# A change to a kernel

A Trainium2 kernel in raw Bass. Each change is traced through the code before it is run; then its result is given, and at the end why.

## The inputs

From the reference program:

~~~python
D_MODEL = 2048
BATCH = 1
SEQ = 512
DEPTH = 1
CHUNK = 64
MEM_LEN = 256
EPS = 1e-6
GDN_HEAD_DIM = 128
GDN_WIDTH = D_MODEL // 2
GDN_HEADS = GDN_WIDTH // GDN_HEAD_DIM
CONV_WIDTH = 4
S5_WIDTH = D_MODEL // 2
S5_GROUP = 16
S5_GROUPS = S5_WIDTH // S5_GROUP
S5_STATE = 64
XA_HEADS = 4
XA_WIDTH = D_MODEL // 2
XA_HEAD_DIM = XA_WIDTH // XA_HEADS
N_BRANCHES = 3
IN_SPLITS = (3 * GDN_WIDTH, GDN_WIDTH, GDN_HEADS, GDN_HEADS, S5_WIDTH, S5_WIDTH, XA_WIDTH, XA_WIDTH, N_BRANCHES * D_MODEL)
kernel_name = 'hybrid_gdn_s5_memxattn_block'
_drawn_inputs = setup_inputs
def setup_inputs(seed: int = 0) -> dict:
    key = jax.random.key(seed)
    ks = jax.random.split(key, 28)
    f32 = jnp.float32
    L, G, P = DEPTH, S5_GROUPS, S5_STATE
    def nrm(k, shape, scale):
        return jax.random.normal(k, shape, f32) * scale
    in_width = sum(IN_SPLITS)
    dt = jnp.exp(jax.random.uniform(ks[6], (L, GDN_HEADS), f32, math.log(1e-3), math.log(1e-1)))
    n_idx = jnp.arange(P, dtype=f32)
    return {
        'x': nrm(ks[0], (BATCH, SEQ, D_MODEL), 1.0),
        'mem': nrm(ks[1], (BATCH, MEM_LEN, D_MODEL), 1.0),
        'norm_g': 1.0 + nrm(ks[2], (L, D_MODEL), 0.02),
        'w_in': nrm(ks[3], (L, D_MODEL, in_width), D_MODEL ** -0.5),
        'conv_w': nrm(ks[4], (L, CONV_WIDTH, 3 * GDN_WIDTH), CONV_WIDTH ** -0.5),
        'gdn_a_log': jnp.log(jax.random.uniform(ks[5], (L, GDN_HEADS), f32, 1.0, 16.0)),
        'gdn_dt_bias': dt + jnp.log(-jnp.expm1(-dt)),
        'gdn_norm_g': 1.0 + nrm(ks[7], (L, GDN_HEAD_DIM), 0.02),
        's5_lambda_re': -0.5 + nrm(ks[8], (L, G, P), 0.01),
        's5_lambda_im': math.pi * n_idx + nrm(ks[9], (L, G, P), 0.01),
        's5_log_dt': jax.random.uniform(ks[10], (L, G), f32, math.log(1e-3), math.log(1e-1)),
        's5_b_re': nrm(ks[11], (L, G, P, S5_GROUP), (2 * S5_GROUP) ** -0.5),
        's5_b_im': nrm(ks[12], (L, G, P, S5_GROUP), (2 * S5_GROUP) ** -0.5),
        's5_c_re': nrm(ks[13], (L, G, S5_GROUP, P), (2 * P) ** -0.5),
        's5_c_im': nrm(ks[14], (L, G, S5_GROUP, P), (2 * P) ** -0.5),
        's5_d': nrm(ks[15], (L, S5_WIDTH), 1.0),
        's5_w_glu': nrm(ks[16], (L, S5_WIDTH, 2 * S5_WIDTH), S5_WIDTH ** -0.5),
        'mem_norm_g': 1.0 + nrm(ks[17], (L, D_MODEL), 0.02),
        'w_kv_mem': nrm(ks[18], (L, D_MODEL, 2 * XA_WIDTH), D_MODEL ** -0.5),
        'w_br_a': nrm(ks[19], (L, GDN_WIDTH, D_MODEL), GDN_WIDTH ** -0.5),
        'w_br_b': nrm(ks[20], (L, S5_WIDTH, D_MODEL), S5_WIDTH ** -0.5),
        'w_br_c': nrm(ks[21], (L, XA_WIDTH, D_MODEL), XA_WIDTH ** -0.5),
        'w_out': nrm(ks[22], (L, D_MODEL, D_MODEL), D_MODEL ** -0.5),
        'final_g': 1.0 + nrm(ks[23], (D_MODEL,), 0.02),
    }
def setup_inputs(seed=0):
    import zlib
    import numpy as np
    out = dict(_drawn_inputs(seed))
    spreads = {}
    factors = {'norm_g': 5.057,
     'gdn_norm_g': 31.615,
     's5_lambda_re': 64.0,
     's5_lambda_im': 64.0,
     's5_log_dt': 64.0,
     's5_b_re': 64.0,
     's5_b_im': 64.0,
     's5_c_re': 64.0,
     's5_c_im': 64.0,
     'mem_norm_g': 8.0,
     'final_g': 8.274}
    for name, (base, spread) in spreads.items():
        noise = np.random.default_rng([zlib.crc32(name.encode()), seed]).standard_normal(out[name].shape)
        drawn = base * np.exp(spread * noise) if base else spread * noise
        out[name] = __import__('jax').numpy.asarray(drawn.astype(out[name].dtype))
    for name, factor in factors.items():
        out[name] = (out[name] * factor).astype(out[name].dtype)
    return out
~~~

## The kernel

This version passes the check below. Parts that the changes do not touch are left out, as marked.

~~~python
from contextlib import ExitStack
import numpy as np
import concourse.bass as bass
from concourse import mybir
F32 = mybir.dt.float32
F32R = mybir.dt.float32r
ALU = mybir.AluOpType
ACT = mybir.ActivationFunctionType
AX_X = mybir.AxisListType.X
P = 128
S = 512
D = 2048
# ... lines 13 to 15 left out
KW = W // P
MEM = 256
MT = MEM // P
HEADS = 8
# ... lines 20 to 61 left out
def count(j, first, per):
    return j[0] * per + (first + per * j[1])
# ... lines 64 to 73 left out
def build(nc, x, mem, norm_g, w_in, conv_w, a_log, dt_bias, gdn_g, lam_re, lam_im, log_dt, b_re, b_im,
          c_re, c_im, s5_d, w_glu, mem_g, w_kv, w_a, w_b, w_c, w_out, final_g, consts, out):
    with ExitStack() as ctx:
# ... lines 77 to 164 left out
            k.du = sb(area, "du", [NT, P])
# ... lines 166 to 203 left out
        with ExitStack() as area:
# ... lines 205 to 209 left out
            with ExitStack() as b:
# ... lines 211 to 216 left out
                with ExitStack() as a:
                    k.yst = sb(a, "yst", [KW, S])
# ... lines 219 to 259 left out
        k.kq, k.pm, k.lm, k.qkt, k.lt_s = \
            sems("kq", "pm", "lm", "qkt", "lt_s")
# ... lines 262 to 275 left out
        k.y_in, k.y_act, k.y_hi, k.y_lo, k.sig = \
            sems("y_in", "y_act", "y_hi", "y_lo", "sig")
# ... lines 278 to 306 left out
B_MIX = B_XA + 8 * XH
PER = 10
B_GT = B_MIX + PER * HEADS
B_GLU = B_GT + KD
# ... lines 311 to 334 left out
def split_hi(k, act, w0, per=0, j=(0, 0), halves=(0, 1)):
    slot = w0 % 2
    for half in halves:
        c = slice(half * 1024, (half + 1) * 1024)
        wait(act, k.w_in_half[2 * slot + half], count(j, 16 * (w0 // 2 + 1), 8 * per))
        wait(act, k.w_used, count(j, 2 * w0 + half - 3, 2 * per))
        act.activation(k.wh[slot][:, c], k.raw[slot][:, c], ACT.Copy).then_inc(k.w_hi, 1)
def split_lo(k, dve, w0, per=0, j=(0, 0), halves=(0, 1)):
    slot = w0 % 2
    for half in halves:
        c = slice(half * 1024, (half + 1) * 1024)
        wait(dve, k.w_hi, count(j, 2 * w0 + half + 1, 2 * per))
        dve.tensor_tensor(k.wl[slot][:, c], k.raw[slot][:, c], k.wh[slot][:, c].bitcast(F32),
                          ALU.subtract).then_inc(k.w_lo, 1)
# ... lines 349 to 367 left out
def sync_program(k, sp):
# ... lines 369 to 433 left out
    def gate_loads(i, *ts):
        for t in ts:
            load_fm(k, sp, B_GT + t, 2, (i, 0), k.w_in, count((i, 0), G0 + (4 * HEADS + t) * P, 2 * P))
# ... lines 437 to 465 left out
def pool_program(k, pool):
# ... lines 467 to 482 left out
    def mixer(j, l):
# ... lines 484 to 516 left out
        def masks():
            wait_apart(k, pool, k.dec, count(j, 2, 2))
            pool.tensor_tensor(k.dl[:, :, :], k.dl[:, :, :],
                               k.mat["strict"].unsqueeze(1).to_broadcast([P, NT, P]), ALU.mult).then_inc(k.pm, 1)
            wait_apart(k, pool, k.pm, count(j, 1, 4))
            wait_apart(k, pool, k.rn, count(j, 8, 8))
            pool.tensor_tensor(k.dl[:, :, :], k.dl[:, :, :],
                               k.hk[:, 2, :].unsqueeze(2).to_broadcast([P, NT, P]), ALU.mult).then_inc(k.pm, 1)
            pool.tensor_tensor(k.du[:, :, :], k.du[:, :, :],
                               k.mat["upper"].unsqueeze(1).to_broadcast([P, NT, P]), ALU.mult).then_inc(k.pm, 1)
        def decayed_queries():
            wait_apart(k, pool, k.silu, count(j, 1, 3))
            wait_apart(k, pool, k.er_s, count(j, 1, 1))
            pool.tensor_tensor(k.qd[:, :, :], k.qc[:, :].rearrange("p (n c) -> p n c", n=NT), k.er[:, :, :],
                               ALU.mult).then_inc(k.pm, 1)
# ... lines 532 to 561 left out
    pool.dma_start(k.yst[:, :, :], k.y_d.rearrange("(t p) s -> p t s", p=P)).then_inc(k.y_in, 16)
# ... lines 563 to 610 left out
def tensor_program(k, pe):
# ... lines 612 to 737 left out
    def values(j):
        pe.wait_ge(k.silu, count(j, 3, 3))
        wait(pe, k.og, count(j, 0, 2))
        for n in range(NT):
            mm = pe.transpose(ps[2][:, n * P:(n + 1) * P], k.vc[:, n * P:(n + 1) * P], ident)
        mm.then_inc(k.vtr, 1)
    def keys(j):
        pe.wait_ge(k.silu, count(j, 2, 3))
        wait(pe, k.oroot, count(j, 0, 1))
        for n in range(NT):
            mm = pe.transpose(ps[6][:, n * P:(n + 1) * P], k.kc[:, n * P:(n + 1) * P], ident)
        mm.then_inc(k.ktr, 1)
# ... lines 750 to 783 left out
    def pairs_x(j):
        wait_apart(k, pe, k.lt_s, count(j, 2, 2))
# ... lines 786 to 828 left out
    def chunk_output(j, n):
# ... lines 830 to 833 left out
        if n == 0:
            pe.wait_ge(k.pm, count(j, 4, 4))
# ... lines 836 to 868 left out
    def mixer(a, j, l, blocks=PER):
# ... lines 870 to 902 left out
        if j: keys(j)
        until(25)
        if j: values(j)
# ... lines 906 to 1026 left out
def scalar_program(k, act):
# ... lines 1028 to 1040 left out
    for t, (gain, hi, _) in enumerate(memory_tiles(k)):
        if t in (9, 14):
            split_hi(k, act, B_XA, halves=[t // 12])
# ... lines 1044 to 1059 left out
    def x_tiles(first, last):
        for t, (gain, hi, _) in list(enumerate(normed_tiles(k)))[first:last]:
# ... lines 1062 to 1105 left out
    def attention(a, j):
        for b in range(8):
            if a: split_hi(k, act, B_XA + b + 1, 8, a)
            if j and b < 2: at_exp(j, 2 * b); at_exp(j, 2 * b + 1)
            if a: at_out(a, b)
    def first_attention(a):
        split_hi(k, act, B_XA + 1, 8, a)
        memory_squares()
        at_out(a, 0)
        split_hi(k, act, B_XA + 2, 8, a)
        x_squares()
        at_out(a, 1)
        split_hi(k, act, B_XA + 3, 8, a)
        x_rows()
        at_out(a, 2)
        split_hi(k, act, B_XA + 4, 8, a)
# ... lines 1122 to 1124 left out
        split_hi(k, act, B_XA + 5, 8, a, [0])
        x_tiles(10, KD)
        split_hi(k, act, B_XA + 5, 8, a, [1])
        at_out(a, 4)
        split_hi(k, act, B_XA + 6, 8, a)
        s5_parameters()
        at_out(a, 5)
        split_hi(k, act, B_XA + 7, 8, a)
        delta_parameters()
        at_out(a, 6)
        split_hi(k, act, B_XA + 8, 8, a)
# ... lines 1136 to 1167 left out
    def gate_out(b):
        g = 4 * HEADS + b
        act.wait_ge(k.w_used, 2 * (B_GT + b + 1))
# ... lines 1171 to 1200 left out
        act.activation(k.rq[:, :], k.qc[:, :], ACT.Square, scale=P * EPS ** 0.5).then_inc(k.sq, 1)
    def row_decays(j):
        act.wait_ge(k.rsum, count(j, 16, 16))
        wait(act, k.st_s, count(j, 0, 3))
        wait(act, k.pm, count(j, 0, 4))
        act.activation(k.er[:, :, :], k.gx[:, :, :], ACT.Exp).then_inc(k.er_s, 1)
    def key_root(j):
        act.wait_ge(k.rn, count(j, 6, 8))
        act.activation(k.hk[:, 3, :], k.hk[:, 0, :], ACT.Sqrt).then_inc(k.root, 1)
    def decays(j):
        act.wait_ge(k.dd, count(j, 2, 3))
        act.activation(k.du[:, :, :], k.du[:, :, :], ACT.Exp).then_inc(k.dec, 1)
        act.wait_ge(k.dd, count(j, 3, 3))
        act.activation(k.dl[:, :, :], k.dl[:, :, :], ACT.Exp, scale=-1.0).then_inc(k.dec, 1)
    def keep_z(j):
        wait(act, k.g_st, count(j, 0, 16))
        act.activation(k.zk[:, :], k.zs[:, :], ACT.Copy).then_inc(k.z_kept, 1)
    def weights_out(l):
        act.wait_ge(k.wt, count(l, 1, 1))
        act.activation(k.dl[:, :, :], ps[2][:, :].rearrange("p (n c) -> p n c", n=NT), ACT.Copy, scale=-1.0).then_inc(k.wtn, 1)
    def new_values(l, n):
        act.wait_ge(k.vp, count(l, n + 1, 4))
        act.activation(k.vn[:, n, :], ps[6][:, n * P:(n + 1) * P], ACT.Copy).then_inc(k.vn_s, 1)
    def output_squares(l):
        act.wait_ge(k.op, count(l, 4, 4))
        act.activation(k.lt[:, :, :], ps[2][:, :].rearrange("p (n c) -> p n c", n=NT), ACT.Square).then_inc(k.osq, 1)
    def output_root(l):
        act.wait_ge(k.sso, count(l, 1, 1))
        act.activation(k.lt[:, :, :], ps[6][:, :].rearrange("p (n c) -> p n c", n=NT), ACT.Sqrt, bias=col["epssq"],
                       scale=1 / P).then_inc(k.oroot, 1)
    def mixer(a, j, l, gate=None, blocks=PER, x=None):
        def end_of(b):
            if x and b < 2: at_exp(x, 2 * b); at_exp(x, 2 * b + 1)
            if b < blocks - 1 or gate is not None:
                tile_out(a, b) if gate is None else gate_out(gate + b)
            if b < blocks - 1:
                split_hi(k, act, B_MIX + b + 2, PER, a)
        if l: weights_out(l)
        split_hi(k, act, B_MIX + 1, PER, a, [0])
        if l: new_values(l, 0)
        split_hi(k, act, B_MIX + 1, PER, a, [1])
        if l: new_values(l, 1)
        if j: tile_out(j, M_XB)
        if l: new_values(l, 2); new_values(l, 3)
        if j: input_halves(j)
        if l: output_squares(l)
        end_of(0)
        if j: row_decays(j); decays(j); s5_matrices(j)
        if l: output_root(l)
        if j: key_root(j); s5_tables(j, 0); query_squares(j)
        end_of(1)
        if blocks > 2:
            if j: s5_tables(j, 1)
            end_of(2)
            end_of(3)
            if j: keep_z(j)
            end_of(4)
            if j: s5_tables(j, 2)
            end_of(5)
            end_of(6)
            if j: s5_tables(j, 3)
            end_of(7)
            if gate is None: activation_of(a, 0)
            end_of(8)
            if gate is None: activation_of(a, 1); activation_of(a, 2)
            end_of(9)
    mixer((0, 0), None, None, x=(XH, -1))
    act.wait_ge(k.xa_st0, 16 * XH)
    act.wait_ge(k.xa_st1, 16 * XH)
    mixer((1, 0), (0, 0), None)
    for i in range(2, HEADS):
        mixer((i, 0), (i, -1), (i, -2))
    mixer((HEADS, 0), (HEADS, -1), (HEADS, -2), gate=0)
    mixer((HEADS + 1, 0), None, (HEADS, -1), gate=PER, blocks=2)
    end_phase(k, act, 1)
    def y_tiles(first, last):
        for t in range(first, last):
            act.wait_ge(k.y_act, t + 1)
            act.activation(k.gh[:, t, :], k.yst[:, t, :], ACT.Copy).then_inc(k.y_hi, 1)
    split_hi(k, act, B_GT + 13)
# ... lines 1281 to 1290 stand in the diff
    split_hi(k, act, B_GT + 15, halves=[1])
    gate_out(14)
    split_hi(k, act, B_GLU)
    gate_out(15)
    def glu(j, *ts):
        for t in ts:
            split_hi(k, act, B_GLU + t + 1, 2, j)
            act.wait_ge(k.w_used, count(j, 2 * (B_GLU + t + 1), 4))
            wait(act, [k.gb_st0, k.gb_st1][t], count(j, 0, 16))
            act.activation([k.gg0, k.gg1][t][:, :], ps[2 + t][:, :], ACT.Sigmoid).then_inc(k.sig, 1)
    def branch_hi(n, tiles=range(KW)):
        hi, _ = branch_halves(k, n)
        if tiles[0] == 0:
            act.wait_ge(k.ga_in, 16 * (n + 1))
            if n == 0:
                act.wait_ge(k.w_used, 2 * B_GLU)
            if n == 2:
                act.wait_ge(k.w_used, 2 * B_BR)
        for t in tiles:
            act.activation(hi[:, t, :], k.gst[:, t, :], ACT.Copy).then_inc(k.g_hi, 1)
    def merged_hi(t):
        act.wait_ge(k.mrg, KD + t + 1)
        act.activation(k.uh[:, t, :], k.merged[:, t, :], ACT.Copy).then_inc(k.m_hi, 1)
    for b in range(KW):
        glu((b // 2, 0), b % 2)
        if 3 <= b < 7:
            branch_hi(0, (2 * b - 6, 2 * b - 5))
    for n in range(3):
        for b in range(KW):
            split_hi(k, act, B_BR + KW * n + b + 1)
            if n == 0 and 2 <= b < 6:
                branch_hi(1, (2 * b - 4, 2 * b - 3))
            if n == 1:
                branch_hi(2, (b,))
            if n == 2 and b:
                merged_hi(2 * b - 2)
                merged_hi(2 * b - 1)
    split_hi(k, act, B_OUT + 1)
    merged_hi(KD - 2)
    merged_hi(KD - 1)
    for c in range(4):
        for kb in range(4):
            w = B_OUT + 4 * c + kb + 1
            if B_OUT + 1 < w < N_BLOCKS:
                split_hi(k, act, w)
        for m in range(NT):
            n = 4 * c + m
            act.wait_ge(k.h_s, n + 1)
            wait(act, k.h_sq, n)
            act.activation(k.xsq[:, :], k.hrow[:, m, c * S:(c + 1) * S], ACT.Square,
                           accum_out=k.ssq[:, m, c:c + 1]).then_inc(k.h_sq, 1)
            if c == 3:
                act.wait_ge(k.r_sum, m + 1)
                act.activation(k.stat[:, 8 + m:9 + m], k.stat[:, m:m + 1], ACT.Sqrt, bias=col["eps"], scale=1 / D).then_inc(k.r_root, 1)
                act.wait_ge(k.r_rec, m + 1)
                act.activation(k.hrow[:, m, 0:W], k.hrow[:, m, 0:W], ACT.Copy, scale=k.stat[:, 16 + m:17 + m]).then_inc(k.fin_a, 1)
def vector_program(k, dve):
    ps, mat, blk, col, stat, tp, hp = k.ps, k.mat, k.blk, k.col, k.stat, k.tp, k.hp
    done = [0]
    def step(instruction):
        instruction.then_inc(k.link, 1)
        done[0] += 1
        dve.wait_ge(k.link, done[0])
    tt, ts, stt = dve.tensor_tensor, dve.tensor_scalar, dve.scalar_tensor_tensor
    def parameter_rows():
        dve.wait_ge(k.cst_in, 128)
        dve.tensor_copy(k.rows2[64:96, :].rearrange("q (g s) -> q g s", g=2),
                        k.ldt2[64:96, :].unsqueeze(2).to_broadcast([32, 2, NS])).then_inc(k.md_rows, 1)
    def parameter_columns():
        dve.wait_ge(k.prm_ps, 2)
        dve.tensor_copy(k.prm2[:, :], ps[7][:, 0:P]).then_inc(k.prm, 1)
        dve.wait_ge(k.prm, 2)
    def sum_of_squares(m, n):
        for c in range(4):
            row = k.xs[:, m, c * S:(c + 1) * S]
            step(stt(k.gk[c % 2][:, :], row, 1.0, row, ALU.mult, ALU.mult, accum_out=k.xss[:, n, c:c + 1]))
    dve.wait_ge(k.prm_ps, 1)
    dve.tensor_copy(k.prm1[:, :], ps[4][:, 0:P]).then_inc(k.prm, 1)
    dve.wait_ge(k.prm, 1)
    for t, (gain, hi, lo) in enumerate(memory_tiles(k)):
        if t in (9, 14):
            split_lo(k, dve, B_XA, halves=[t // 12])
# ... lines 1373 to 1402 left out
    def x_tiles(first, last):
        for t, (gain, hi, lo) in list(enumerate(normed_tiles(k)))[first:last]:
# ... lines 1405 to 1494 left out
    def attention(a, j):
        for b in range(8):
            if a: split_lo(k, dve, B_XA + b + 1, 8, a)
            if j: at_small(j, b)
            if j and a and b == 4: scale_keys(a)
    def first_attention(a):
        split_lo(k, dve, B_XA + 1, 8, a)
# ... lines 1502 to 1504 left out
        split_lo(k, dve, B_XA + 2, 8, a)
        x_squares(2)
        x_sums()
        split_lo(k, dve, B_XA + 3, 8, a)
        x_rows()
        split_lo(k, dve, B_XA + 4, 8, a)
        x_tiles(0, 10)
        split_lo(k, dve, B_XA + 5, 8, a, [0])
        x_tiles(10, KD)
        split_lo(k, dve, B_XA + 5, 8, a, [1])
# ... lines 1515 to 1519 left out
        split_lo(k, dve, B_XA + 6, 8, a)
        s5_angles()
        s5_factors()
        split_lo(k, dve, B_XA + 7, 8, a)
        delta_parameters()
        split_lo(k, dve, B_XA + 8, 8, a)
# ... lines 1526 to 1548 left out
                r = slice(64 * g, 64 * g + 64)
                tt(k.bpad[r, n, :, 0, g, :], k.bt[r, 2 * n, :, :], k.bt[r, 2 * n + 1, :, :], op).then_inc(w, 1)
        for n, names in enumerate((("even", "odd"), ("neven", "nodd"))):
            for g in range(2):
                ts(k.cpad[:, n, g, :], k.craw[:, n, :], col[names[g]], None, ALU.mult).then_inc(w, 1)
    def input_rows(j):
        dve.wait_ge(k.mx_out, count(j, M_XB + 1, PER))
        tt(k.xbl[:, :], k.xb[:, :], k.xbh[:, :].bitcast(F32), ALU.subtract).then_inc(k.xb_l, 1)
    def input_halves(j):
        dve.wait_ge(k.bp_h, count(j, 1, 1))
        rows = k.bpad[:, :, :, :, :, :].rearrange("p n q r g i -> p (n q) r (g i)")
        raw, high = (rows[:, :, r:r + 1, :].to_broadcast([P, 8, 2, 2 * GS]) for r in (0, 2))
        tt(rows[:, :, 1:4:2, :], raw, high, ALU.subtract).then_inc(k.bp_l, 1)
        dve.wait_ge(k.bp_l, count(j, 1, 2))
        dve.tensor_copy(rows[:, :, 0, :], rows[:, :, 2, :]).then_inc(k.bp_l, 1)
    def convolve(j, part, passes=range(CONV)):
        src, dst = [k.qraw, k.kraw, k.vraw][part], [k.qc, k.kc, k.vc][part]
        n = count(j, 4 * part, 12)
        taps = k.prm1[:, 0:96].rearrange("p (n r h) -> p n r h", n=CONV, r=3)
        dve.wait_ge(k.mx_out, count(j, part + 1, PER))
        wait(dve, k.kq, count(j, 0, 1))
        wait(dve, k.kk, count(j, 0, 1))
        wait(dve, k.vtr, count(j, 0, 1))
        wait(dve, k.sq, count(j, 0, 1))
        wait(dve, k.pm, count(j, 0, 4))
        for t in passes:
            if t == 0:
                ts(dst[:, :], src[:, 0:S], taps[:, 0, part, at(j):at(j) + 1], None, ALU.mult).then_inc(k.conv, 1)
                continue
            dve.wait_ge(k.conv, n + t)
            stt(dst[:, :], src[:, t:t + S], taps[:, t, part, at(j):at(j) + 1], dst[:, :], ALU.mult, ALU.add).then_inc(k.conv, 1)
    def differences(j):
        dve.wait_ge(k.rsum, count(j, 16, 16))
        wait(dve, k.vp, count(j, 0, 4))
        wait(dve, k.op, count(j, 0, 4))
        tt(k.dl[:, :, :], k.gx[:, :, :], rows(hp[:, 1, :, at(j)]), ALU.subtract).then_inc(k.dd, 1)
        dve.wait_ge(k.dd, count(j, 1, 3))
        ts(k.du[:, :, :], k.dl[:, :, :], 0.0, None, ALU.min).then_inc(k.dd, 1)
        ts(k.dl[:, :, :], k.dl[:, :, :], 0.0, None, ALU.max).then_inc(k.dd, 1)
    def key_scales(j):
        dve.wait_ge(k.kk, count(j, 1, 1))
        wait(dve, k.pm, count(j, 0, 4))
        wait(dve, k.vp, count(j, 0, 4))
        wait(dve, k.kscale, count(j, 0, 1))
        for n in range(NT):
            stt(k.dl[:, n, :], ps[7][:, n * P:(n + 1) * P], 1.0, mat["ident"], ALU.mult, ALU.mult,
                accum_out=k.hk[:, 0, n:n + 1]).then_inc(k.rn, 1)
        dve.wait_ge(k.rn, count(j, 4, 8))
        ts(k.hk[:, 0, :], k.hk[:, 0, :], EPS, None, ALU.add).then_inc(k.rn, 1)
        dve.wait_ge(k.rn, count(j, 5, 8))
        dve.reciprocal(k.hk[:, 0, :], k.hk[:, 0, :]).then_inc(k.rn, 1)
        dve.wait_ge(k.rn, count(j, 6, 8))
        tt(k.hk[:, 1, :], k.hk[:, 0, :], hp[:, 2, :, at(j)], ALU.mult).then_inc(k.rn, 1)
        tt(k.hk[:, 2, :], k.hk[:, 0, :], hp[:, 0, :, at(j)], ALU.mult).then_inc(k.rn, 1)
    def values(j):
        dve.wait_ge(k.root, count(j, 1, 1))
        tt(k.hk[:, 3, :], k.hk[:, 3, :], hp[:, 0, :, at(j)], ALU.mult).then_inc(k.kscale, 1)
        dve.wait_ge(k.vtr, count(j, 1, 1))
        dve.wait_ge(k.kscale, count(j, 1, 1))
        tt(k.vb[:, :, :], chunked(ps[2][:, :]), rows(k.hk[:, 3, :]), ALU.mult).then_inc(k.vb_s, 1)
    def keys(j):
        dve.wait_ge(k.ktr, count(j, 1, 1))
        dve.wait_ge(k.dec, count(j, 2, 2))
        wait(dve, k.wt, count(j, 0, 1))
        wait(dve, k.sp_s, count(j, 0, 3))
        dve.wait_ge(k.pm, count(j, 3, 4))
        dve.wait_ge(k.rn, count(j, 7, 8))
        tt(k.kbg[:, :, :], chunked(ps[6][:, :]), rows(k.hk[:, 1, :]), ALU.mult).then_inc(k.kb, 1)
        tt(k.kd[:, :, :], chunked(ps[6][:, :]), k.du[:, :, P - 1:P].to_broadcast([P, NT, P]), ALU.mult).then_inc(k.kb, 1)
    def system(j):
        dve.wait_ge(k.kk, count(j, 1, 1))
        dve.wait_ge(k.pm, count(j, 2, 4))
        wait(dve, k.lx, count(j, 0, 6))
        for r in range(0, P, B):
            tt(k.lb[r:r + B, :, :], chunked(ps[7][:, :])[r:r + B, :, r:r + B], k.dl[r:r + B, :, r:r + B],
               ALU.mult).then_inc(k.tu_s, 1)
    def lower_turned(j):
        dve.wait_ge(k.pm, count(j, 3, 4))
        wait(dve, k.orn, count(j, 0, 1))
        for r, c in ((slice(0, 2 * B), B), (slice(2 * B, 3 * B), 3 * B)):
# ... lines 1629 to 1635 stand in the diff
        dve.transpose(k.lbt[:, :, :], k.lb[:, :, :]).then_inc(k.tu_s, 1)
        tt(k.tb[:, :, :], k.lb[:, :, :], rep_chunks(blk["low1"], B), ALU.mult).then_inc(k.tu_s, 1)
        dve.wait_ge(k.tu_s, count(j, 6, 8))
        tt(k.tb[:, :, :], rep_chunks(blk["ident"], B), k.tb[:, :, :], ALU.subtract).then_inc(k.tu_s, 1)
        dve.wait_ge(k.tu_s, count(j, 7, 8))
        dve.transpose(k.ub[:, :, :], k.tb[:, :, :]).then_inc(k.tu_s, 1)
    def blocked(bank, m=B):
        return bank[:, 0:NT * m].rearrange("p (n c) -> p n c", n=NT)
    def level_x(j, l):
        dve.wait_ge(k.lx, count(j, l, 6))
        tt(k.xb5[:, :, :], blocked(ps[2]), rep_chunks(blk[f"low{2 ** l}"], B), ALU.mult).then_inc(k.xm, 1)
    def level_p(j, l):
        dve.wait_ge(k.lp, count(j, l, 6))
        tt(k.tb[:, :, :], k.tb[:, :, :], blocked(ps[6]), ALU.subtract).then_inc(k.tus, 1)
        dve.wait_ge(k.tus, count(j, 2 * l - 1, 17))
        if l < 4:
            dve.transpose(k.ub[:, :, :], k.tb[:, :, :]).then_inc(k.tus, 1)
        else:
            for r in range(0, P, B):
                dve.transpose(k.tu[r:r + B, :, r:r + B], k.tb[r:r + B, :, :]).then_inc(k.tus, 1)
            for r in (0, B):
                dve.tensor_copy(k.th[r:r + B, :, r:r + B], k.tb[r:r + B, :, :]).then_inc(k.tus, 1)
    def pairs_x(j):
        dve.wait_ge(k.lx, count(j, 5, 6))
        for r in (B, 3 * B):
            tt(k.xb5[r:r + B, :, :], blocked(ps[2])[r:r + B],
               k.hk[r:r + B, 2, :].unsqueeze(2).to_broadcast([B, NT, B]), ALU.mult).then_inc(k.xm, 1)
    def pairs_p(j):
        dve.wait_ge(k.lp, count(j, 5, 6))
        ts(k.th[B:2 * B, :, 0:B], blocked(ps[6])[B:2 * B], -1.0, None, ALU.mult).then_inc(k.tus, 1)
        for r in (0, 2 * B):
            ts(k.tu[r:r + B, :, r + B:r + 2 * B], blocked(ps[7])[r:r + B], -1.0, None, ALU.mult).then_inc(k.tus, 1)
    def halves_x(j):
        dve.wait_ge(k.lx, count(j, 6, 6))
        tt(k.th[2 * B:P, :, :], blocked(ps[2], 2 * B)[2 * B:P],
           k.hk[2 * B:P, 2, :].unsqueeze(2).to_broadcast([2 * B, NT, 2 * B]), ALU.mult).then_inc(k.xm, 1)
    def halves_p(j):
        dve.wait_ge(k.lp, count(j, 6, 6))
        ts(k.tu[0:2 * B, :, 2 * B:P], blocked(ps[7], 2 * B)[0:2 * B], -1.0, None, ALU.mult).then_inc(k.tus, 1)
    def state(j, n):
        dve.wait_ge(k.sp_s, count(j, n + 1, 3))
        dve.wait_ge(k.op, count(j, n + 1, 4))
        if n == 0:
            dve.tensor_copy(k.st[:, :], ps[7][:, 0:P]).then_inc(k.st_s, 1)
        else:
            stt(k.st[:, :], k.st[:, :], k.er[:, n, P - 1:P], ps[7][:, 0:P], ALU.mult, ALU.add).then_inc(k.st_s, 1)
    def output_sums(j):
        dve.wait_ge(k.osq, count(j, 1, 1))
        dve.wait_ge(k.sq, count(j, 1, 1))
        tt(k.lt[:, :, :], k.lt[:, :, :], chunked(k.rq[:, :]), ALU.add).then_inc(k.osum, 1)
    def gated(j):
        dve.wait_ge(k.oroot, count(j, 1, 1))
        dve.reciprocal(k.tl[:, :, :], k.lt[:, :, :]).then_inc(k.orn, 1)
        dve.wait_ge(k.orn, count(j, 1, 1))
        stt(k.tl[:, :, :], chunked(ps[2][:, :]), k.prm2[:, 104:105], k.tl[:, :, :], ALU.mult, ALU.mult).then_inc(k.og, 1)
        dve.wait_ge(k.og, count(j, 1, 2))
        dve.wait_ge(k.z_kept, count(j, 1, 1))
        tt(chunked(k.zk[:, :]), chunked(k.zk[:, :]), k.tl[:, :, :], ALU.mult).then_inc(k.og, 1)
    def s5_states(j, q, part):
        c, s = [k.tcos0, k.tcos1][q % 2], [k.tsin0, k.tsin1][q % 2]
        gr, gi = k.gr[q], [k.gi0, k.gi1][q % 2]
        n = count(j, 8 * q + 3 * part, 32)
        re, im = ps[3], ps[4]
        if part == 0:
            dve.wait_ge(k.tab, count(j, 3 * q + 3, 12))
            dve.wait_ge(k.bu, count(j, q + 1, 4))
            wait(dve, k.dem, count(j, 6 * (q - 1), 24))
            if q == 0:
                wait(dve, k.yp, count(j, 0, 1))
                wait(dve, k.y_st, count(j, 0, 16))
        if part and q == 0:
            dve.wait_ge(k.x4_in, count(j, 256, 256))
        g, x1, x2, op = (gi, im, re, ALU.subtract) if part else (gr, re, im, ALU.add)
        tt(k.ma[:, :], x1[:, :], c[:, :], ALU.mult).then_inc(k.mod, 1)
        tt(k.mb[:, :], x2[:, :], s[:, :], ALU.mult).then_inc(k.mod, 1)
        dve.wait_ge(k.mod, n + 2)
        tt(g[:, :], k.ma[:, :], k.mb[:, :], op).then_inc(k.mod, 1)
        dve.wait_ge(k.mod, n + 3)
        if part:
            for g in (gr, gi):
                dve.tensor_tensor_scan(g[:, :], k.s5p[:, 0, 4 * at(j) + q:4 * at(j) + q + 1].to_broadcast([P, S]), g[:, :], 0.0,
                                       ALU.mult, ALU.add).then_inc(k.mod, 1)
    def s5_sum(j):
        dve.wait_ge(k.yp, count(j, 1, 1))
        stt(k.ma[:, :], k.xb[:, :], k.prm2[:, 96 + at(j):97 + at(j)], ps[5][:, :], ALU.mult, ALU.add).then_inc(k.ysum, 1)
    def mixer(a, j, l, blocks=PER, heads=True, x=None):
        def split(b, half):
            if b < blocks:
                split_lo(k, dve, B_MIX + b + 1, PER, a, [half])
            if x and half: at_small(x, b)
        split(0, 0)
        if l: state(l, 0)
        if l: s5_sum(l)
        split(0, 1)
        if l: state(l, 1)
        if j: input_rows(j); s5_matrices(j)
        if l: state(l, 2)
        if j: input_halves(j)
        if l: output_sums(l)
        split(1, 0)
        if j: key_scales(j); differences(j)
        split(1, 1)
        if l: gated(l)
# ... lines 1739 to 1745 stand in the diff
        if heads: convolve(a, 0)
        if j: s5_states(j, 1, 0)
        split(4, 0)
        if j: level_x(j, 1); s5_states(j, 1, 1); level_p(j, 1)
        split(4, 1)
        if heads: convolve(a, 1, (0, 1))
        if j: level_x(j, 2)
        split(5, 0)
        if j: level_p(j, 2); s5_states(j, 2, 0); level_x(j, 3)
        split(5, 1)
        if j: s5_states(j, 2, 1); level_p(j, 3)
        split(6, 0)
        if j: level_x(j, 4)
        split(6, 1)
        if heads: convolve(a, 1, (2, 3))
        split(7, 0)
        if j: level_p(j, 4)
        if heads: convolve(a, 2, (0, 1))
        if j: pairs_x(j); s5_states(j, 3, 0)
        split(7, 1)
        if j: pairs_p(j)
        if heads: convolve(a, 2, (2, 3))
        if j: halves_x(j)
        split(8, 0)
        if j: s5_states(j, 3, 1)
        split(8, 1)
        if j: halves_p(j)
        split(9, 0)
        split(9, 1)
    dve.wait_ge(k.pad_zero, 4)
    mixer((0, 0), None, None, x=(XH, -1))
    dve.wait_ge(k.xa_st0, 16 * XH)
    dve.wait_ge(k.xa_st1, 16 * XH)
    dve.memset(k.tu[:, :, :], 0.0).then_inc(k.tu_zero, 1)
    dve.memset(k.th[:, :, :], 0.0).then_inc(k.tu_zero, 1)
    dve.wait_ge(k.tu_zero, 2)
    mixer((1, 0), (0, 0), None)
    for i in range(2, HEADS):
        mixer((i, 0), (i, -1), (i, -2))
    mixer((HEADS, 0), (HEADS, -1), (HEADS, -2), heads=False)
    mixer((HEADS + 1, 0), None, (HEADS, -1), 2, False)
    end_phase(k, dve, 1)
    def y_tiles(first, last):
        for t in range(first, last):
            dve.wait_ge(k.y_hi, t + 1)
# ... lines 1791 to 1798 stand in the diff
    split_lo(k, dve, B_GLU)
    def glu(j, *blocks):
        for t in blocks:
            gg, zv, gv = [k.gg0, k.gg1][t], [k.zv0, k.zv1][t], [k.gv0, k.gv1][t]
            split_lo(k, dve, B_GLU + t + 1, 2, j)
            dve.wait_ge(k.sig, count(j, t + 1, 2))
            tt(gg[:, :], ps[t][:, :], gg[:, :], ALU.mult).then_inc(gv, 1)
            dve.wait_ge(gv, count(j, 1, 2))
            dve.wait_ge([k.zb_in0, k.zb_in1][t], count(j, 16, 16))
            tt(gg[:, :], gg[:, :], zv[:, :], ALU.mult).then_inc(gv, 1)
    def branch_lo(n, tiles=range(KW)):
        hi, lo = branch_halves(k, n)
        for t in tiles:
            dve.wait_ge(k.g_hi, KW * n + t + 1)
            tt(lo[:, t, :], k.gst[:, t, :], hi[:, t, :].bitcast(F32), ALU.subtract).then_inc(k.g_lo, 1)
    def merged_lo(t):
        dve.wait_ge(k.m_hi, t + 1)
        tt(k.ul[:, t, :], k.merged[:, t, :], k.uh[:, t, :].bitcast(F32), ALU.subtract).then_inc(k.m_lo, 1)
    def merge(n, b):
        dve.wait_ge(k.gt_in[b % 2], 16 * (4 * n + b // 2 + 1))
        for half in range(2):
            t = 2 * b + half
            bank = ps[4 + t % 4][:, :].unsqueeze(1)
            gate = [k.gates0, k.gates1][b % 2][:, half:half + 1, :]
            m = k.merged[:, t:t + 1, :]
            dve.wait_ge(k.w_used, 2 * (B_BR + KW * n + b) + half + 1)
            if n == 0:
                tt(m, bank, gate, ALU.mult).then_inc(k.prod, 1)
            else:
                tt(gate, bank, gate, ALU.mult).then_inc(k.prod, 1)
                dve.wait_ge(k.prod, KD * n + t + 1)
                tt(m, m, gate, ALU.add).then_inc(k.mrg, 1)
    for b in range(KW):
        glu((b // 2, 0), b % 2)
        if 3 <= b < 7:
            branch_lo(0, (2 * b - 6, 2 * b - 5))
    for n in range(3):
        for b in range(KW):
            split_lo(k, dve, B_BR + KW * n + b + 1)
            if n == 0 and 2 <= b < 6:
                branch_lo(1, (2 * b - 4, 2 * b - 3))
            if n == 1:
                branch_lo(2, (b,))
            merge(n, b)
            if n == 2 and b:
                merged_lo(2 * b - 2)
                merged_lo(2 * b - 1)
    split_lo(k, dve, B_OUT + 1)
    merged_lo(KD - 2)
    merged_lo(KD - 1)
    dve.wait_ge(k.fg_in, 16)
    for c in range(4):
        for kb in range(4):
            w = B_OUT + 4 * c + kb + 1
            if B_OUT + 1 < w < N_BLOCKS:
                split_lo(k, dve, w)
        dve.wait_ge(k.xr_in, 64 * (c + 1))
        for m in range(NT):
            if m < 3:
                dve.wait_ge(k.o_ps, 3 * c + m + 1)
            else:
                dve.wait_ge(k.w_used, 2 * (B_OUT + 4 * c + 4))
            tt(k.hrow[:, m, c * S:(c + 1) * S], ps[4 * (c % 2) + m][:, :], k.xr[:, m, :],
               ALU.add).then_inc(k.h_s, 1)
            if c == 3:
                scalar = k.stat[:, 16 + m:17 + m]
                dve.wait_ge(k.h_sq, 13 + m)
                dve.reduce_sum(stat[:, m:m + 1], k.ssq[:, m, :], AX_X).then_inc(k.r_sum, 1)
                dve.wait_ge(k.r_root, m + 1)
                dve.reciprocal(scalar, stat[:, 8 + m:9 + m]).then_inc(k.r_rec, 1)
                dve.wait_ge(k.r_rec, m + 1)
                dve.wait_ge(k.h_fg, 3 * NT)
                ts(k.hrow[:, m, W:3 * S], k.hrow[:, m, W:3 * S], scalar, None, ALU.mult).then_inc(k.h_fg, 1)
                stt(k.hrow[:, m, 3 * S:D], k.hrow[:, m, 3 * S:D], scalar, k.fg[:, 3 * S:D], ALU.mult, ALU.mult).then_inc(k.h_fg, 1)
        if c < 3:
            for m in range(NT):
                a = slice(c * S, (c + 1) * S)
                dve.wait_ge(k.h_sq, 4 * c + m + 1)
                tt(k.hrow[:, m, a], k.hrow[:, m, a], k.fg[:, a], ALU.mult).then_inc(k.h_fg, 1)
_INS = ["x", "mem", "norm_g", "w_in", "conv_w", "gdn_a_log", "gdn_dt_bias", "gdn_norm_g", "s5_lambda_re",
# ... lines 1879 to 1893 left out
~~~

## The check

Each version is built for the chip and then run in the instruction-level simulator with its race detector on. The run must end, and the outputs must be finite and agree with the reference within bounds. A version can fail by a data race, a semaphore race, a deadlock, NaN or inf, wrong values, a read of memory that it has not written, or a refusal by the build. The simulator fills memory that was never written with NaN and refuses most reads of bytes that still belong to an earlier tile.

## Change 1, to the kernel above

~~~diff
--- before.py
+++ after.py
@@ -1281,10 +1281,13 @@
     gate_out(12)
     split_hi(k, act, B_GT + 14, halves=[0])
     act.wait_ge(k.y_in, 16)
-    for t in range(KW):
-        act.activation(k.yst[:, t, :], k.yst[:, t, :], ACT.Gelu_apprx_tanh).then_inc(k.y_act, 1)
+    def y_gelu(first, last):
+        for t in range(first, last):
+            act.activation(k.yst[:, t, :], k.yst[:, t, :], ACT.Gelu_apprx_tanh).then_inc(k.y_act, 1)
+    y_gelu(0, 4)
+    split_hi(k, act, B_GT + 14, halves=[1])
+    y_gelu(4, KW)
     y_tiles(0, 2)
-    split_hi(k, act, B_GT + 14, halves=[1])
     gate_out(13)
     split_hi(k, act, B_GT + 15, halves=[0])
     y_tiles(2, KW)
@@ -1629,7 +1632,7 @@
             tt(k.lt[r, :, c:P], chunked(ps[7][:, :])[r, :, c:P], k.du[r, :, c:P], ALU.mult).then_inc(k.lt_s, 1)
     def queries(j):
         dve.wait_ge(k.kq, count(j, 1, 1))
-        dve.wait_ge(k.pm, count(j, 3, 4))
+        dve.wait_ge(k.lt_s, count(j, 2, 2))
         tt(k.du[:, :, :], chunked(ps[2][:, :]), k.du[:, :, :], ALU.mult).then_inc(k.qkt, 1)
     def first_blocks(j):
         dve.wait_ge(k.tu_s, count(j, 4, 8))
@@ -1739,7 +1742,7 @@
         split(2, 0)
         if j: s5_states(j, 0, 0); s5_states(j, 0, 1)
         split(2, 1)
-        if j: system(j); first_blocks(j); lower_turned(j); keys(j); values(j)
+        if j: keys(j); values(j); system(j); first_blocks(j); lower_turned(j)
         split(3, 0)
         if j: queries(j)
         split(3, 1)
@@ -1791,8 +1794,8 @@
             tt(k.gl[:, t, :], k.yst[:, t, :], k.gh[:, t, :].bitcast(F32), ALU.subtract).then_inc(k.y_lo, 1)
     split_lo(k, dve, B_GT + 13)
     split_lo(k, dve, B_GT + 14, halves=[0])
+    split_lo(k, dve, B_GT + 14, halves=[1])
     y_tiles(0, 2)
-    split_lo(k, dve, B_GT + 14, halves=[1])
     split_lo(k, dve, B_GT + 15, halves=[0])
     y_tiles(2, KW)
     split_lo(k, dve, B_GT + 15, halves=[1])
~~~

### Trace

1. The hunks, in diff order.
   - Scalar tail: the eight GELUs on `k.yst` (`y_act`) are cut into 0..3 and 4..7. `split_hi(k, act, B_GT + 14, halves=[1])` moves between them, ahead of `y_tiles(0, 2)` (`w_hi`, `wh[slot]`, `y_hi`).
   - `queries`: the wait on `k.pm` at `count(j, 3, 4)` becomes `k.lt_s` at `count(j, 2, 2)`. It guards `k.du`.
   - Vector mixer: `keys; values` now come before `system; first_blocks; lower_turned`. Touched, besides constants and parameters: `ps[6]`, `ps[2]`, `ps[7]`, `kbg`, `kd`, `vb`, `hk`, `lb`, `lbt`, `tb`, `ub`, `lt`, `dl`, `du`.
   - Vector tail: `split_lo` of half 1 of B_GT+14 moves ahead of `y_tiles(0, 2)`.

2. Scalar tail. Does the moved split block? Its wait is `w_used >= 2*(B_GT+14)+1-3 = 2*B_GT+26`. The preceding `gate_out(12)` already waits for `2 * (B_GT + 13)`, the same number, so `wh` is free. Its `w_in_half` load target is unchanged, and the split of B_GT+12 that frees `raw` is upstream of that `w_used`. GELU t raises `y_act` to t+1. Trips 0, 4 and 7 give 1, 5 and 8. `y_tiles(0, 2)` waits for 1 and 2, and `y_tiles(2, KW)` for 3 to 8, all after `y_gelu(4, KW)` in the queue. No tile is run twice and none is dropped. The order of `w_hi` increments is unchanged: halves 0 and 1 of block 14, then 15.

3. Vector tail. `split_lo` waits for `w_hi >= 2*(B_GT+14)+2`, which Scalar issues before any `y_hi`. Vector then waits for `y_hi` 1 and 2, which Scalar issues next. Scalar needs nothing from these `y_tiles` to get there. `gate_out(13)` needs block B_GT+13, whose low halves precede all of this. No cycle closes here.

4. `queries`. Is `lt_s` at 2 per head met by exactly the right work? `lower_turned` has two passes, each with `.then_inc(k.lt_s, 1)`. Head 0 reaches 2, head 3 reaches 8, head 7 reaches 16, and `count(j, 2, 2)` gives the same; PE's `pairs_x` uses the same count. `lower_turned(j)` precedes `queries(j)` in Vector's queue, so it is no self-wait. The dropped `pm` wait ordered Pool's write of `du`. Both `keys(j)` and `lower_turned(j)` wait for `pm` at 4j+3 earlier on the same engine, so that order survives. `lower_turned` reads `du`, which `queries` overwrites; the new wait is on those reads completing. The read of `du[:, :, P-1:P]` in `keys` is further back in the same strict FIFO.

5. Can `keys` and `values` run before `system`? `keys` needs `ktr`, `dec`, `wt` and `sp_s` of the previous head, `pm` 3 and `rn` 7. `rn` comes from `key_scales`, and `dec` from Scalar's `decays` fed by `differences`, both earlier. In `masks`, `pm` 2 and 3 are adjacent and wait only for `dec`, `pm` and `rn`. `sp_s` was already consumed by `state(l, 2)`; `wt` precedes the `weights_out(l)` chain. `root` is issued in Scalar's `key_root(j)`, ahead of `end_of(1)`, whose high split Vector's block-2 splits consume.

6. That leaves `ktr` and `vtr` from PE: does PE await `tu_s` or `lt_s` before its `keys(j)`, `until(25)`, `values(j)`? Lines 870 to 902 are left out. Visible evidence: PE's `keys` waits for `silu` and `oroot`, its `values` for `silu` and `og`, all produced earlier. `until(25)` was already satisfiable before `split(3, 0)`, since Vector's `values(j)` stood there. Level products land in `ps[2]` and `ps[6]` and Vector drains them only after `values(j)` in both versions. Had PE written them before its transposes, it would have overwritten them undrained, so the `tu_s` consumers come after PE's `values`. `lt_s` is seen consumed in `pairs_x`, later still.

7. Does anything overwrite what `system` and `lower_turned` now read later? They read `ps[7]`, `dl` and `du`. The next visible `ps[7]` results are those of `pairs_p`, after PE's `pairs_x` with its `lt_s` wait. PE's `kq` goes to `ps[2]`, another bank. The next writer of `dl` is `weights_out`, behind `wt` of this head and so behind the inversion fed by `tu_s`. `du` is next written by `queries`, closed in step 4.

8. Are the new early writes safe? `vb` is freed by `wait(dve, k.vp, count(j, 0, 4))` in `key_scales`; `kbg` and `kd` keep their `wt` and `sp_s` waits. `hk` row 3 is scaled after `root`, and `system` uses no `hk`. `lt` keeps its `orn` wait. Inside `first_blocks` the `tu_s` counts 4, 6 and 7 are untouched. No operand shape or engine changes.

9. The riskiest change is Vector waiting for `vtr` before `system`; the left-out PE lines hold the residual risk, but the bank use in step 6 argues against a cycle. The riskiest access, the in-place write of `du`, is closed by `dve.wait_ge(k.lt_s, count(j, 2, 2))`. A pass is forecast.

Verdict before the run: it passes the check (chance of passing: 88 in 100).

### Result

The version passed the check.

## Why change 1 passed

A near version failed with a data race:

~~~text
RaceCondition: Single-core race (core 0)
WRITE(du) without proper synchronization with prior op READ(du) which is DVE instruction #346, but this WRITE is only synchronized with DVE instructions through #344.
Prior Instruction I-5293 : DVE TensorTensor wait:S[pm]>=3 out=[dt.float32@lt_set+32:[[512, 64], [128, 4], [1, 96]]] in=[dt.float32@bank7_set+32:[[512, 64], [128, 4], [1, 96]], dt.float32@du_set+32:[[512, 64], [128, 4], [1, 96]]] op=AluOpType.mult  update:S[lt_s]++1
[cut]
~~~

From that version to this one:

~~~diff
--- before.py
+++ after.py
@@ -1282,8 +1282,11 @@
     split_hi(k, act, B_GT + 14, halves=[0])
     act.wait_ge(k.y_in, 16)
-    for t in range(KW):
-        act.activation(k.yst[:, t, :], k.yst[:, t, :], ACT.Gelu_apprx_tanh).then_inc(k.y_act, 1)
+    def y_gelu(first, last):
+        for t in range(first, last):
+            act.activation(k.yst[:, t, :], k.yst[:, t, :], ACT.Gelu_apprx_tanh).then_inc(k.y_act, 1)
+    y_gelu(0, 4)
+    split_hi(k, act, B_GT + 14, halves=[1])
+    y_gelu(4, KW)
     y_tiles(0, 2)
-    split_hi(k, act, B_GT + 14, halves=[1])
     gate_out(13)
     split_hi(k, act, B_GT + 15, halves=[0])
@@ -1630,5 +1633,5 @@
     def queries(j):
         dve.wait_ge(k.kq, count(j, 1, 1))
-        dve.wait_ge(k.pm, count(j, 3, 4))
+        dve.wait_ge(k.lt_s, count(j, 2, 2))
         tt(k.du[:, :, :], chunked(ps[2][:, :]), k.du[:, :, :], ALU.mult).then_inc(k.qkt, 1)
     def first_blocks(j):
@@ -1792,6 +1795,6 @@
     split_lo(k, dve, B_GT + 13)
     split_lo(k, dve, B_GT + 14, halves=[0])
+    split_lo(k, dve, B_GT + 14, halves=[1])
     y_tiles(0, 2)
-    split_lo(k, dve, B_GT + 14, halves=[1])
     split_lo(k, dve, B_GT + 15, halves=[0])
     y_tiles(2, KW)
~~~

The riskiest place is `queries`, which overwrites `k.du` in place after `lower_turned` has read it. Before the change, `keys(j); values(j)` stood between them. `values` ends with a Vector instruction behind `dve.wait_ge(k.kscale, count(j, 1, 1))`; that self-wait on a later increment of the same engine covered the reads in `lower_turned`. The reorder moves `lower_turned` last, and no Vector self-wait then stands between it and `queries` except the new one.

The near version had the reorder but kept `dve.wait_ge(k.pm, count(j, 3, 4))`, which orders Pool's work but not the reads in `lower_turned`. The message names READ(du) by #346, a TensorTensor that updates `lt_s` over 64 partitions and 96 columns: the first pass of `lower_turned`. The write is the multiply in `queries`, the only access to `du` whose wait the repair changes, synchronized only through #344, likely the `tb` subtract awaited by `tu_s` 7 in `first_blocks`.

`dve.wait_ge(k.lt_s, count(j, 2, 2))` waits for both passes. The rule, from the message: program order on Vector does not order a write after an earlier read without a wait or an explicit drain. The tail move of half 1 keeps its `w_hi` and `w_used` counts.

On a chip. No chip run of this version is shown, and a pass in the simulator leaves that open.

The trace in hindsight. The forecast was right, and step 4 decided it: the new wait covers `lower_turned`'s two reads, 2 per head, 8 at head 3 and 16 at head 7. One reason in step 4 is incomplete: without a wait on a later Vector instruction, the read in `keys` being "further back in the same strict FIFO" does not order it. The message faults just such a Vector pair. What orders it is the `kscale` wait in `values`, after `keys`, and the `tu_s` and `lt_s` waits after that. Step 4's "it is no self-wait" is false as worded: Vector itself raises `lt_s`, so it is a self-wait, and it cannot block because both increments precede it in the queue.

Steps 5 and 6 lean on left-out PE lines, and step 6's `until(25)` argument is an inference; the result settles that no deadlock or race follows in the simulator. The counts in steps 2 and 3 recompute correctly.

To carry over. When Vector blocks are reordered, list the self-waits the moved blocks supplied to their neighbours, and check that an in-place overwrite still comes behind an explicit drain or a wait that covers the last reader of those bytes, on its own increment or on a later one of the same engine.
